# A change to a kernel

A Trainium2 kernel in raw Bass. Each change is traced through the code before it is run; then its result is given, and at the end why.

## The inputs

From the reference program:

~~~python
D_MODEL = 1024
BATCH = 1
SEQ = 512
DEPTH = 1
CHUNK = 64
GROUP_W = 512
N_GROUPS = 3
D_MIX = N_GROUPS * GROUP_W
H_A = 4
DH_A = GROUP_W // H_A
CONV_K = 4
POOL_WINDOWS = (2, 4, 8, 16)
N_POOL = len(POOL_WINDOWS)
DC_B = GROUP_W // N_POOL
H_C = 4
DH_C = GROUP_W // H_C
N_MEM = 256
EPS = 1e-6
_SIZES = (2 * GROUP_W, GROUP_W, GROUP_W, GROUP_W, 2 * H_A, GROUP_W, GROUP_W, GROUP_W, GROUP_W)
N_IN = sum(_SIZES)
_OFFS = tuple(int(v) for v in np.cumsum(_SIZES)[:-1])
SG_CHUNK = 128
SG_WIDTH = D_MODEL
SG_GROUPS = 8
SG_GROUP_DIM = SG_WIDTH // SG_GROUPS
GLA_HEADS = 4
GLA_KEY_DIM = D_MODEL // 2
GLA_VAL_DIM = D_MODEL
GLA_HEAD_K = GLA_KEY_DIM // GLA_HEADS
GLA_HEAD_V = GLA_VAL_DIM // GLA_HEADS
GLA_GATE_RANK = 16
GLA_GATE_TEMP = 16.0
GLA_CHUNK = 64
D_FF = 4 * D_MODEL
LN_EPS = 1e-5
DEEPNORM_ALPHA = (2.0 * DEPTH) ** 0.25
DEEPNORM_BETA = (8.0 * DEPTH) ** -0.25
D_IN = sum(SPLITS)
SPLIT_POINTS = [int(s) for s in np.cumsum(SPLITS)[:-1]]
def setup_inputs(seed=0):
    out = dict(first_inputs(seed))
    for name, value in second_inputs(seed + 1).items():
        if name != "x":
            out[name + "_2"] = value
    return out
def setup_inputs(seed=0):
    import zlib
    import numpy as np
    out = dict(_drawn_inputs(seed))
    spreads = {}
    factors = {'conv_b': 8.0,
     'mem_norm_g': 8.0,
     'b_in_2': 6.169,
     'sg_ln_g_2': 53.465,
     'sg_ln_b_2': 200.0,
     'sg_b_s_2': 6.223,
     'gla_w_gate2_2': 3.219,
     'gla_b_gate_2': 7.963,
     'gla_norm_g_2': 6.806,
     'ln1_b_2': 2.818,
     'ln2_b_2': 2.738,
     'pool_scale': 2.736,
     'mlstm_norm_g': 2.744}
    for name, (base, spread) in spreads.items():
        noise = np.random.default_rng([zlib.crc32(name.encode()), seed]).standard_normal(out[name].shape)
        drawn = base * np.exp(spread * noise) if base else spread * noise
        out[name] = __import__('jax').numpy.asarray(drawn.astype(out[name].dtype))
    for name, factor in factors.items():
        out[name] = (out[name] * factor).astype(out[name].dtype)
    return out
~~~

## The kernel

This version passes the check below. Parts that the changes do not touch are left out, as marked.

~~~python
import numpy as np
P = 128
S = 512
D = 1024
TT = S // P
KC = D // P
NMEM = 256
MT = NMEM // P
H = 4
GW = 512
RMS_EPS = 1e-6
LN_EPS = 1e-5
SCALE = float(P) ** -0.5
ALPHA = 2.0 ** 0.25
TEMP = 16
THIN = 16
STACK = 6 * THIN
# ... lines 18 to 20 left out
K1 = 1024
DV = 256
WARM_UP = 18
PAD = 8
# ... lines 25 to 27 left out
M1, M5, M6, M4, M3, M7, M2 = range(7)
# ... lines 29 to 36 left out
LN2_ORDER = (2, 3, 0, 1)
# ... lines 38 to 41 left out
def block_list(a):
# ... lines 43 to 67 left out
    low = 5 * D
    fm("q2", w_in2, 2 * D, D // 2)
    fm("k2", w_in2, 2 * D + D // 2, D // 2)
    tm("a_v", w_in2, D, D, (0, 1))
    fm("a_u", w_in2, 0, D)
    fm("g_a", w_in2, low + 16, D)
    fm("r", w_in2, 4 * D, D)
    fm("g_b", w_in2, low + 16 + D, D)
    fm("ff1", w_ff1, 0, 256)
    return blocks
def two_blocks(nc, a, out, x1_spill, m_spill, s_spill):
# ... lines 79 to 89 left out
    for n, (_, name, _) in enumerate(blocks):
# ... lines 91 to 96 left out
    def at(name, shape, offset, dt=f32):
        return nc.alloc_sbuf_tensor_at(name, shape, dt, offset=offset)
    def place(name, shape, dt=f32, size=4):
        n = int(np.prod(shape[1:])) * size
        t = at(name, shape, top[0], dt)
        top[0] += (n + 31) // 32 * 32
        return t
    RAW = [place(f"w_raw{i}", [P, 2048]) for i in range(2)]
    WH = [place(f"w_hi{i}", [P, 2048], f32r) for i in range(2)]
    WL = [place(f"w_lo{i}", [P, 2048], f32r) for i in range(2)]
    XS = top[0]
    top[0] += 32 * K1
    TURNED = top[0]
    TH = place("act_t_hi", [P, KC, S], f32r)
    TL = place("act_t_lo", [P, KC, S], f32r)
    A = top[0]
    top[0] += 88 * K1 + 64
    IDENT = place("ident", [P, P])
    TRIU = place("triu", [P, P])
    ONES = place("ones", [P, P])
    ROWS = place("reversed_rows", [P, 1], mybir.dt.uint32)
    VC = place("vector_columns_sb", [P, P + 2 + H + 2 * KC])
    THIN_RAW = place("thin_w_raw", [P, KC, THIN])
# ... lines 120 to 122 left out
    PINV = place("pool_edge", [P, 4, 16])
    NHALF = place("minus_half", [P, H])
    SSQ = place("mean_squares", [P, 16])
    RST = place("rstd", [P, 16])
    RTMP = place("rstd_tmp", [P, H])
    G8 = place("gates", [P, TT, 2 * H])
    LF = place("log_f", [P, TT, H])
    GT1 = place("gate_tmp", [P, TT, H])
    GG = place("i_minus_F", [P, TT, H])
    FS = place("F", [P, TT, H])
    FLOOR = place("den_floor", [P, TT, H])
    RDEN_PLACE = top[0]
    RDEN = place("den", [P, TT])
    NMR = at("minus_mean_times_rstd", [P, TT], RDEN_PLACE)
    SMX_PLACE = top[0]
    SMX = place("neg_max", [P, H])
    LNE = at("ln_epsilon", [P, 1], SMX_PLACE)
# ... lines 140 to 145 stand in the diff
    WL.append(at("w_lo2", [P, 2048], A + 48 * K1, f32r))
    WH.append(at("w_hi3_first", [P, 2048], TURNED, f32r))
    WL.append(at("w_lo3_first", [P, 2048], TURNED + 8 * K1, f32r))
# ... lines 149 to 153 left out
    MEM = at("mem", [P, MT, D], A + 32 * K1)
# ... lines 155 to 168 left out
    EE = at("decay", [P, H * S], XS)
# ... lines 170 to 172 left out
    QEC = at("q_decayed_right_halves", [P, H * S // 2], XS + 8 * K1)
    KE = at("k_decayed", [P, H * S], XS + 16 * K1)
    KEP = at("k_decayed_left_halves", [P, H * S // 2], XS + 16 * K1)
# ... lines 176 to 180 left out
    QKL = at("decayed_products", [P, H * S // 2], XS + 16 * K1)
# ... lines 182 to 184 left out
    SC = at("gla_scores", [P, H * TT, P], XS + 24 * K1)
    SCL = at("gla_scores_lo", [P, H, TT, P], XS + 24 * K1, f32r)
    RES = at("residual", [P, TT, D], A)
    XN = at("x_normed", [P, TT, D], A + 16 * K1)
    Y = at("y", [P, 12, S], A + 16 * K1)
# ... lines 190 to 200 left out
    XR = [[at(f"x_t_raw{u}{m}", [P, KC, 256], o + 8 * K1 * m) for m in range(2)] for u, o in enumerate((A + 16 * K1, A))]
    VOR = [at(f"w_vo_sums{i}", [P, 2048], o) for i, o in
           enumerate((A + 80 * K1 + 64, A + 32 * K1, A + 56 * K1, A + 64 * K1))]
    YOR = [at(f"w_out_sums{i}", [P, 2048], o) for i, o in enumerate((A + 56 * K1, A + 72 * K1))]
    VM_RAW = at("w_raw_vm0", [P, 2048], A + 64 * K1 + 64)
    VO0 = [at(f"w_vo_first_{s}", [P, 2048], XS + 8 * K1 * i, f32r) for i, s in enumerate(("hi", "lo"))]
    VOH, VOL = ([at(f"x_t_sum{i}_{s}", [P, 4, 256], o, f32r) for i, o in enumerate(places)]
                for s, places in (("hi", (XS, XS + 8 * K1, A + 76 * K1, A + 80 * K1)),
                                  ("lo", (XS + 4 * K1, XS + 12 * K1, XS + 12 * K1, A + 84 * K1))))
    FG = at("final_g_all", [P, D], A + 80 * K1 + 64)
    WG2 = at("w_gate2_repeated", [STACK, S], A + 84 * K1 + 64)
    PROB = [at(f"probs{i}", [P, H, NMEM], A + 56 * K1 + 4 * K1 * i) for i in range(2)]
    UP = at("u_padded", [P, 4, PAD + S], A + 40 * K1)
    PW = [at(f"pool_sum{i}", [P, PAD + S], A + 49 * K1 + 2560 * i) for i in range(2)]
    POOLW = at("pool_w_sb", [P, 4, P], A + 64 * K1)
    POOLWL = at("pool_w_lo", [P, 4, P], A + 64 * K1, f32r)
    POOLWH = at("pool_w_hi", [P, 4, P], A + 66 * K1, f32r)
# ... lines 218 to 223 stand in the diff
    K2 = at("k2", [P, H * S], A + 24 * K1)
    CUM = at("cum", [P, H * S], A + 32 * K1)
    V2 = at("v2", [P, TT, D], A + 40 * K1)
    V2H = at("v2_hi", [P, TT, D], A + 16 * K1, f32r)
    V2L = at("v2_lo", [P, TT, D], A + 40 * K1, f32r)
    SCH = at("gla_scores_hi", [P, H, TT, P], A + 32 * K1, f32r)
    VH = at("v_hat", [P, TT, D], A + 56 * K1)
    R = at("r_silu", [P, KC, S], A + 56 * K1)
    BV = at("b_v_all", [P, D], A + 72 * K1)
    WST = at("w_s_t", [P, 8, P], A + 72 * K1)
    BAV = at("b_av_all", [P, D], A + 76 * K1)
    BS = at("b_s_all", [P, 8, P], A + 76 * K1)
    ALT = at("a_low_t_hi_lo_hi", [STACK, S], A + 86 * K1 + 64, f32r)
    WG2S = at("w_gate2_hi_hi_lo", [STACK, S], A + 32 * K1, f32r)
    SGG = at("sg_g_all", [P, D], A + 80 * K1)
    SGB = at("sg_b_all", [P, D], A + 84 * K1)
    STATE = at("gla_state", [P, H, 256], A + 80 * K1)
    OJ = at("gla_o", [P, D], A + 84 * K1)
    L1G = at("ln1_g_all", [P, D], A + 72 * K1)
# ... lines 243 to 248 left out
    OLEFT = (XS, TURNED, TURNED + 8 * K1, TURNED + 16 * K1, XS + 24 * K1, A + 24 * K1)
    OLH, OLL = ([at(f"m_left{i}_{s}", [P, 4, 256], o + d, f32r) for i, o in enumerate(OLEFT)] for s, d in (("hi", 0), ("lo", 4 * K1)))
    OSUM = at("m_sum", [P, 4, 256], TURNED + 24 * K1)
# ... lines 252 to 257 left out
    UPH = [at(f"w_ff1_hi{i}", [P, 4, 256], o, f32r) for i, o in
           enumerate((base + 16 * K1, base + 20 * K1, base + 24 * K1, base + 28 * K1, A + 80 * K1))]
    UPL = [at(f"w_ff1_lo{i}", [P, 4, 256], o, f32r) for i, o in
           enumerate((base + 32 * K1, base + 36 * K1, base + 40 * K1, base + 44 * K1, A + 84 * K1))]
    S2 = at("hidden_sum_2", [P, QUADS, 4, 256], XS + 16 * K1)
    L2G = at("ln2_g_all", [P, D], XS + 16 * K1)
    L2B = at("ln2_b_all", [P, D], XS + 20 * K1)
    MH = [WH[0], at("w_hi3", [P, 2048], XS, f32r), WH[1]]
    ML_ = [WL[0], at("w_lo3", [P, 2048], XS + 8 * K1, f32r), WL[1]]
    MRAW = [at("w_raw2", [P, 2048], TURNED), RAW[0], RAW[1], at("w_raw3", [P, 2048], TURNED + 8 * K1)]
    MX = [TURNED + 16 * K1, A + 80 * K1, TURNED + 24 * K1, XS + 24 * K1]
    MXH = [at(f"hidden_hi{i}", [P, 4, 256], o, f32r)[:, :, :] for i, o in enumerate(MX)]
    MXL = [at(f"hidden_lo{i}", [P, 4, 256], o + 4 * K1, f32r)[:, :, :] for i, o in enumerate(MX)]
# ... lines 271 to 275 left out
    C_NORM, C_MEMN, C_CW, C_CB, C_MN, C_PS = 0, 8, 16, 48, 56, 60
# ... lines 277 to 281 left out
    with ctx:
        bank = [ctx.enter_context(nc.psum_tensor(f"bank{b}", [P, 512], f32)) for b in range(8)]
        def sem(name):
            return ctx.enter_context(nc.semaphore(name))
# ... lines 286 to 301 left out
        x_hi, x_lo = sem("x_hi_done"), sem("x_lo_done")
        bank_full = [sem(f"bank_full{b}") for b in range(8)]
        bank_free = [sem(f"bank_free{b}") for b in range(8)]
# ... lines 305 to 311 stand in the diff
                                                        ("poolw", "bv", "ws_and_bs", "sg", "w_vm0", "ln"))
        m_spilled, x1_spilled, x1_back, stored = (sem(s) for s in ("m_spilled", "x1_spilled", "x1_back", "stored"))
        ones_set, zeros_set, masks_set = (sem(s) for s in ("ones_set", "zeros_set", "masks_set"))
        squared, rstd_done = sem("squares_summed"), sem("rstd_done")
# ... lines 316 to 323 left out
        pooled, yb_done, x1_done = sem("pooled"), sem("yb_done"), sem("x1_done")
        lg_min, lg_softplus = sem("logit_min"), sem("logit_softplus")
# ... lines 326 to 333 stand in the diff
        vo_sum, vo_left_hi, vo_left_lo = (sem("x_t_sums" + s) for s in ("", "_hi", "_lo"))
# ... lines 335 to 340 stand in the diff
        turn, uses, block_done = {}, [0] * 8, {}
        def full(eng, key):
            b, u = turn[key]
            eng.wait_ge(bank_full[b], u + 1)
            return bank[b]
        def free(ins, key):
            ins.then_inc(bank_free[turn[key][0]], 1)
        def drained(eng, key):
            b, u = turn[key]
            eng.wait_ge(bank_free[b], u + 1)
# ... lines 351 to 366 left out
        WO_LEFT = (M1, M2, M5, "m0", "m1", M3, M6, M7, M4)
# ... lines 368 to 380 left out
        VO_AFTER = {GATES: (M1,), GATES + 1: (M2, M5), GATES + 2: (M3, M6), GATES + 3: (M7, M4),
# ... lines 382 to 393 left out
        def left_of(i, s):
            if i == M6:
                return S2[:, s, :, :]
            m, k = {M1: (0, 0), M5: (1, 0), M4: (1, 1), M3: (0, 0), M7: (1, 1), M2: (0, 1)}[i]
# ... lines 398 to 400 left out
        vo_w = [w.rearrange("(k c p) (n f) -> k n p c f", p=P, k=2, n=2)
                for w in (a["w_in"][0][:, 2 * GW:4 * GW], a["w_in_2"][0][:, 3 * D:4 * D])]
# ... lines 403 to 499 left out
        def _(pe):
# ... lines 501 to 533 left out
            def vo_product(i, between=None):
# ... lines 535 to 542 left out
                if m == M2: pe.wait_ge(vo_copied, 8 * u + 6)
# ... lines 544 to 707 left out
            def mlstm_sums(h):
                for b in (2, 3, 4):
                    drained(pe, ("ms", h, b))
                if h == 0:
                    for i in (M2, M7, M4):
# ... lines 713 to 761 left out
            def gate_logits():
                drained(pe, "thin_low")
                pe.wait_ge(gate2_lo, 1)
                for h in range(H):
                    dst = take(4 + h, ("lg", h))
                    give(pe.matmul(dst[:, :], WG2S[:, tile_of(h)], ALT[:, :], start=True, stop=True), ("lg", h))
# ... lines 768 to 772 left out
            def gla_pairs(level, half):
# ... lines 774 to 780 left out
                dst = take(6 + half, ("lv", level, half))
                for i in range(TT):
                    c = (half * TT + i) * P
# ... lines 784 to 790 stand in the diff
                if j == 0:
                    for h in range(H):
                        drained(pe, ("kdT", h))
                    pe.wait_ge(qcum_done, 1)
# ... lines 795 to 828 left out
            def turn_row(name, done, j):
                pe.wait_ge(done, j + 1)
                for i in range(2):
                    turn_four(lambda c: RES[:, j, tile_of(4 * i + c)], (2 if name == "x1T" else 6) + i, (name, j, i))
# ... lines 833 to 856 left out
            def w_out_products():
# ... lines 858 to 863 left out
                wo_done[M2] = wo_product(1, block_w[WO + 1], 2, onto=(vo_copied, 7))
# ... lines 865 to 1062 left out
        def _(act):
            links = [0]
            def link(ins):
                links[0] += 1
                ins.then_inc(act_chain, 1)
                act.wait_ge(act_chain, links[0])
# ... lines 1069 to 1107 left out
            def vo_first_copies():
                act.wait_ge(vo_first, 2)
                for t in range(2):
                    b = bank[VO_BANK[M1] + t]
                    act.activation(V[:, 2 + t, :, 0:P], quarters(b[:, :]), ACT.Copy).then_inc(vo_copied, 1)
                    act.activation(O[:, t, :], b[:, :], ACT.Copy, scale=-1.0).then_inc(vo_copied, 1)
                    act.activation(O[:, 2 + t, :], b[:, :], ACT.Copy, scale=-1.0).then_inc(vo_copied, 1)
# ... lines 1115 to 1140 left out
            def mean_squares(dst, src, c, before=0):
                if before:
                    act.wait_ge(squared, before)
                act.activation(dst, src, ACT.Square, scale=1 / 32, accum_out=SSQ[:, c:c + 1]).then_inc(squared, 1)
            def gates_softplus():
# ... lines 1146 to 1148 left out
                act.activation(GT1[:, :, :], GT1[:, :, :], ACT.Ln, bias=1.0).then_inc(softplus_done, 1)
            def mem_values_scaled():
                for j in range(MT):
                    drained(act, ("tm", first["vm"], j))
                    act.wait_ge(rstd_done, TT + j + 1)
                    act.activation(VM[:, j, :], VM[:, j, :], ACT.Copy, scale=RST[:, j:j + 1]).then_inc(vm_scaled, 1)
            def den_floor():
                drained(act, "m_columns")
                act.activation(FLOOR[:, :, :], FLOOR[:, :, :], ACT.Exp, scale=-1.0).then_inc(floor_done, 1)
# ... lines 1158 to 1162 left out
            def mlstm_exp(h):
                act.wait_ge(ml_arg, h + 1)
                act.activation(PP[h % 2][:, :], PP[h % 2][:, :], ACT.Exp, scale=-1.0).then_inc(ml_exp, 1)
            def softmax_exp(j):
                act.wait_ge(max_done, j + 1)
                for h in range(H):
                    b = full(act, ("cs", j, h // 2))
                    ins = act.activation(PROB[j % 2][:, h, :], b[:, (h % 2) * NMEM:(h % 2 + 1) * NMEM], ACT.Exp,
                                         bias=SMX[:, h:h + 1], scale=SCALE, accum_out=SSUM[:, h:h + 1])
# ... lines 1172 to 1180 left out
            def logits_softplus():
                for f, kw in ((ACT.Abs, None), (ACT.Exp, {"scale": -1.0}), (ACT.Ln, {"bias": 1.0})):
                    for h in range(H):
# ... lines 1184 to 1186 left out
                        ins = act.activation(b[:, :], b[:, :], f, **(kw or {"bias": col(C_GATE2 + h)}))
                        if f == ACT.Ln:
                            ins.then_inc(lg_softplus, 1)
                    if f != ACT.Ln:
                        link(ins)
# ... lines 1192 to 1198 left out
            def level_exp(l):
                act.wait_ge(lv_arg, 2 * (l + 1))
                act.activation(EE[:, :], EE[:, :], ACT.Exp, scale=1 / TEMP).then_inc(lv_exp, 1)
# ... lines 1202 to 1204 left out
            def squares_o(j):
                if j:
                    full(act, ("oT", j - 1, 1))
                for h in range(H):
                    b = full(act, ("o2", j, h // 2))
                    act.activation(OJ[:, h * DV:h * DV + DV], b[:, (h % 2) * DV:(h % 2 + 1) * DV], ACT.Square,
                                   scale=1 / 16, accum_out=SSQ[:, 10 + h:11 + h]).then_inc(squared, 1)
# ... lines 1212 to 1215 left out
            def x_chunks_hi(n):
                for c in TURN_X[n]:
                    b = full(act, ("xT", c))
                    act.activation(TH[:, c, :], b[:, :], ACT.Copy, scale=col(C_NORM + c)).then_inc(t_hi, 1)
            def side(n):
                if n in (1, 2):
                    for j in (2 * n - 2, 2 * n - 1):
                        act.wait_ge(x_in[j], 16)
                        mean_squares(XN[:, j, :], RES[:, j, :], MT + j)
                if n in (2, first["u"]):
                    i = 0 if n == 2 else 1
                    act.wait_ge(thin_in, 16 * (i + 1))
                    w = THIN_W[i][:, :, :, 0:THIN]
# ... lines 1229 to 1235 stand in the diff
                    link(act.activation(q, q, ACT.Copy, scale=SCALE))
                if n == GATES:
# ... lines 1238 to 1271 left out
                if n == LV + 2 * LEVELS - 5:
                    for half in range(2): last_level_hi(half)
# ... lines 1274 to 1286 stand in the diff
                    for h in range(H):
                        b = full(act, ("kdT", h))
                        act.activation(KDTH[:, h, :, :], quarters(b[:, :]), ACT.Copy).then_inc(split_hi, 1)
# ... lines 1290 to 1305 left out
            def drain(n):
# ... lines 1307 to 1316 left out
                if name in ("q", "k"):
                    c0 = 4 if name == "k" else 0
                    for key, c in fm:
                        b = full(act, key)
                        act.activation(QK[:, c0 + c, :], b[:, :], ACT.Identity, bias=col(C_CB + c0 + c),
                                       scale=col(C_CW + 24 + c0 + c)).then_inc(conv_first, 1)
# ... lines 1323 to 1326 left out
                to = {"u": lambda c: UP[:, c, PAD:PAD + S], "z_a": lambda c: Y[:, c, :],
                      "z_b": lambda c: Y[:, 4 + c, :], "z_c": lambda c: Y[:, 8 + c, :]}.get(name)
                if to:
                    if n == ML:
                        act.wait_ge(vo_left_lo, len(VO_LEFT))
                    for key, c in fm:
                        b = full(act, key)
                        free(act.activation(to(c), b[:, :], ACT.Silu if name[0] == "z" else ACT.Copy), key)
                        if name == "u" and c == 2: pooled_hi(1)
                        if name == "z_b" and c == 0: pooled_hi(3)
                if name in ("q2", "k2"):
                    for key, c in fm:
                        b = full(act, key)
                        if name == "q2":
                            ins = act.activation(Q2[:, c * S:c * S + S], b[:, :], ACT.Identity, bias=col(C_B2 + 16 + c), scale=SCALE)
                        else:
                            ins = act.activation(K2[:, c * S:c * S + S], b[:, :], ACT.Identity, bias=col(C_B2 + 20 + c))
# ... lines 1344 to 1349 left out
                if name in ("a_u", "g_a", "r", "g_b"):
                    for key, c in fm:
                        b = full(act, key)
                        if name == "a_u":
                            free(act.activation(U[:, c, :], b[:, :], ACT.Gelu_apprx_tanh, bias=col(C_B2 + c)), key)
                        if name == "g_a":
                            act.activation(b[:, :], b[:, :], ACT.Sigmoid, bias=col(C_B2G + c)).then_inc(ga_sig, 1)
# ... lines 1357 to 1360 left out
                        if name == "g_b":
                            act.activation(b[:, :], b[:, :], ACT.Sigmoid, bias=col(C_B2G + 8 + c)).then_inc(gb_sig, 1)
# ... lines 1363 to 1389 left out
            def w_out2_operands():
# ... lines 1391 to 1402 left out
                act.activation(WL[4][:, :], WH[4][:, :].bitcast(f32), ACT.Copy, scale=-1.0).then_inc(w2_hi, 1)
# ... lines 1404 to 1407 left out
                act.activation(W2L[:, :], W2H[:, :].bitcast(f32), ACT.Copy, scale=-1.0).then_inc(w2_hi, 1)
# ... lines 1409 to 1417 left out
            def h1_normed(j):
                act.wait_ge(centered, j + 1)
                act.activation(RES[:, j, :], RES[:, j, :], ACT.Identity, bias=NMR[:, j:j + 1],
                               scale=RST[:, j:j + 1]).then_inc(h1_done, 1)
# ... lines 1422 to 1485 left out
            def mem_chunks_hi(c0, c1, s):
                act.wait_ge(memt_in[s], 16)
                for c in range(c0, c1):
                    act.activation(MEMH[:, c, :], MEMT[:, c, :], ACT.Copy, scale=col(C_MEMN + c)).then_inc(t_hi, 1)
# ... lines 1490 to 1536 left out
            def right_hi(p):
                i, s = divmod(p, QUADS)
                if i in (M1, M3, M2):
                    act.wait_ge(quad_raw[s], 16 * (VO_LOADS[s] + 1 + (M1, M3, M2).index(i)))
# ... lines 1541 to 1570 left out
            def square_sum(q, r):
                act.wait_ge(ff1_relu, 3 * (q - 1) + r + 1)
                f = ff1_quadrant(q, *((0, 0), (1, 1), (0, 1))[r])
                act.activation(f, f, ACT.Square).then_inc(f1_done, 1)
            def square_last(q):
                act.wait_ge(last_relu, q)
                f = ff1_quadrant(q, 1, 0)
                act.activation(f, f, ACT.Square).then_inc(f1_done, 1)
# ... lines 1579 to 1614 left out
            square_sum(PAIRS - 1, 2)
            for p in range(2, PRODUCTS):
# ... lines 1617 to 1625 stand in the diff
            def link(ins):
                links[0] += 1
                ins.then_inc(dve_chain, 1)
                dve.wait_ge(dve_chain, links[0])
# ... lines 1630 to 1819 left out
            def mlstm_out(h):
# ... lines 1821 to 1842 left out
                dve.wait_ge(rstd_done, MT + TT + h + 1)
# ... lines 1844 to 1942 left out
            def products(h):
# ... lines 1944 to 1953 left out
                dve.tensor_tensor(QKP[:, :], Q2[:, c], K2[:, c], ALU.mult).then_inc(lv_qk, 1)
# ... lines 1955 to 1957 left out
            def last_level_products():
                half, left, right, view = level_views(LEVELS - 1)
                dve.wait_ge(lv_exp, LEVELS)
                to = [t[:, :].rearrange("p (b t) -> p b t", t=half) for t in (QEC, QKL)]
                dve.tensor_tensor(to[0], view(Q2)[:, :, right], view(EE)[:, :, right], ALU.mult).then_inc(lv_qk, 1)
                dve.tensor_tensor(to[1], view(K2)[:, :, left], view(EE)[:, :, left], ALU.mult).then_inc(lv_qk, 1)
# ... lines 1964 to 1971 left out
            def level_operands(l):
# ... lines 1973 to 1978 left out
                dve.tensor_tensor(QEC[:, :].rearrange("p (b t) -> p b t", t=half), view(Q2)[:, :, right], view(EE)[:, :, right],
                                  ALU.mult).then_inc(lv_qk, 1)
                keys, decays = (t[:, :].rearrange("p (c r b t) -> p r c b t", r=2, b=P // (2 * half), t=2 * half)[:, :, :, :, left]
                                for t in (K2, EE))
                to = KEP[:, :].rearrange("p (c b t) -> p c b t", b=P // (2 * half), t=2 * half)
                dve.tensor_tensor(to[:, :, :, left], keys[:, 0], decays[:, 0], ALU.mult).then_inc(lv_qk, 1)
                dve.tensor_tensor(to[:, :, ::-1, 2 * half - 1:half - 1:-1], keys[:, 1], decays[:, 1], ALU.mult).then_inc(lv_qk, 1)
            def diagonal_merge(h):
# ... lines 1987 to 1991 left out
                to = SC[:, h * TT:h * TT + TT, :].rearrange("p (c r) t -> p c (r t)", r=2)
                free(dve.copy_predicated(to, mask, b[:, :].rearrange("p (c t) -> p c t", c=TT // 2)), ("lv", -1, h))
            def level_merge(l, pair):
# ... lines 1995 to 2005 left out
                to = tiles.rearrange("p c t -> p (c t)").rearrange("p (c b t) -> p c b t", c=TT, t=2 * half)[:, :, :, right]
                mask = MASK[:, l, :].rearrange("p (b t) -> p b t", t=2 * half)[:, :, right]
# ... lines 2008 to 2014 stand in the diff
                cum = CUM[:, :].rearrange("p (c t) -> p c t", t=P)
# ... lines 2016 to 2023 stand in the diff
                dve.wait_ge(chunk_hi, 2 * j + 2)
                lower(SCL[:, :, j, :], scores_of(j), SCH[:, :, j, :]).then_inc(chunk_lo, 1)
# ... lines 2026 to 2031 left out
            def gla_norm(j):
                dve.wait_ge(rstd_done, MT + TT + H + TT + TT + j + 1)
                for i in range(2):
                    b = full(dve, ("o2", j, i))
                    free(dve.tensor_tensor(OJ[:, 512 * i:512 * i + 512].rearrange("p (a b) -> p a b", a=2),
                                           b[:, :].rearrange("p (a b) -> p a b", a=2),
# ... lines 2038 to 2044 stand in the diff
                        if j == 0:
                            ins = dve.tensor_copy(STATE[:, h, :], src)
                        else:
# ... lines 2048 to 2068 left out
            def half_stats(src, j, i):
                return dve.bn_stats(BN[:, j, i, :], src[:, j, 512 * i:512 * i + 512])
            def mean_var(j):
                return dve.bn_aggr(MV[:, j, :], BN[:, j, :, :].rearrange("p a b -> p (a b)"))
            def v_norm(j):
                dve.wait_ge(av_gelu, TT + j + 1)
                half_stats(VH, j, 0)
                link(half_stats(VH, j, 1))
                mean_var(j).then_inc(ln_var, 1)
                dve.wait_ge(sg_in, 32)
                dve.wait_ge(ln_var, j + 1)
                dve.scalar_tensor_tensor(VH[:, j, :], VH[:, j, :], MV[:, j, 0:1], SGG[:, :], ALU.subtract,
                                         ALU.mult).then_inc(v_centered, 1)
                dve.wait_ge(v_centered, j + 1)
                dve.wait_ge(rstd_done, MT + TT + H + TT + j + 1)
                dve.scalar_tensor_tensor(VH[:, j, :], VH[:, j, :], RST[:, j:j + 1], SGB[:, :], ALU.mult,
# ... lines 2085 to 2091 left out
            def sg_gate(i):
                if i == 0:
                    dve.wait_ge(ws_in, 32)
                for g in (2 * i, 2 * i + 1):
                    drained(dve, fm_key("a_u", g))
                    b = full(dve, ("sg", g))
                    link(dve.tensor_tensor(quarters(b[:, :]), quarters(b[:, :]),
# ... lines 2099 to 2105 left out
            def side(n):
                if n in (1, 2):
                    for j in (2 * n - 2, 2 * n - 1):
                        dve.wait_ge(rstd_done, j + 1)
                        dve.tensor_scalar(XN[:, j, :], RES[:, j, :], RST[:, MT + j:MT + j + 1], None, ALU.mult).then_inc(x_normed, 1)
# ... lines 2111 to 2115 left out
                if n == GATES:
                    x_t_raw(0, 1)
                    x_t_raw(0, 0)
                    b, r = full(dve, "thin_gates"), slice(0, 2 * THIN)
# ... lines 2120 to 2129 stand in the diff
                if n == GATES + 1:
                    dve.wait_ge(ident_in, 16)
                    for j in range(MT):
                        dve.wait_ge(rstd_done, TT + j + 1)
                        dve.tensor_scalar(MROWS[:, j, :], IDENT[:, :], RST[:, j:j + 1], None, ALU.mult).then_inc(mem_diagonals, 1)
# ... lines 2135 to 2219 left out
            def row_stats(j, half):
                if j >= 2 and half == 1: dve.wait_ge(vo_added, WO2_ADDS + WO2_PART[P7] + j - 1)
                ins = half_stats(RES, j, half)
                if half == (1 if j < 2 else 0):
                    link(ins)
                    mean_var(j).then_inc(ln_var, 1)
            def h1_times_g(j):
                if j == 0: dve.wait_ge(ln_in, 16)
                full(dve, ("h1T", j, 1))
                dve.tensor_tensor(RES[:, j, :], RES[:, j, :], L1G[:, :], ALU.mult).then_inc(h1_done, 1)
# ... lines 2230 to 2414 left out
            def x1_scale(j):
                dve.wait_ge(fg_wg2_in, 16 * (1 + STACK // THIN))
                dve.wait_ge(rstd_done, MT + TT + H + j + 1)
                r = RES[:, j, :]
                dve.scalar_tensor_tensor(r, r, RST[:, 6 + j:7 + j], FG[:, :], ALU.mult, ALU.mult).then_inc(x1_done, 1)
# ... lines 2420 to 2503 left out
            def squares(m):
# ... lines 2505 to 2548 left out
            def rows(m, n, t):
                return RES[:, 2 * m + t, 512 * n:512 * n + 512]
            def fold(i, t, *quadrants):
                key = ("ff2", i, t)
                b = full(dve, key)
                for m, n, op in quadrants:
                    ins = dve.tensor_tensor(rows(m, n, t), rows(m, n, t), b[:, :], op)
                free(ins, key)
                drained(dve, key)
            def fold_one(t):
                key = ("ff2", M1, t)
# ... lines 2560 to 2565 left out
            def last_stats(j, n):
                link(half_stats(RES, j, n))
                mean_var(j).then_inc(ln_var, 1)
            def last_norm(j, parts=1):
                r = LN2_ORDER.index(j)
                dve.wait_ge(ln_in, 16 * (3 + TT))
                dve.wait_ge(ln_var, 2 * TT + r + 1)
                dve.scalar_tensor_tensor(RES[:, j, :], RES[:, j, :], MV[:, j, 0:1], L2G[:, :], ALU.subtract,
                                         ALU.mult).then_inc(centered, 1)
                dve.wait_ge(centered, TT + r + 1)
                dve.wait_ge(rstd_done, MT + TT + H + 4 * TT + r + 1)
                link(dve.reciprocal(RST[:, j:j + 1], RST[:, j:j + 1]))
                for i in range(parts):
                    h = slice(i * D // parts, (i + 1) * D // parts)
                    dve.scalar_tensor_tensor(RES[:, j, h], RES[:, j, h], RST[:, j:j + 1], L2B[:, h], ALU.mult,
                                             ALU.add).then_inc(h2_done, 1)
            up_sums(1)
            left_sums()
            up_lo_of(1)
            left_sum_lo(SAL[2][:, :, :], turned(H1T, 1, 1), SAH[2][:, :, :], 1)
            up_sums(2)
# ... lines 2587 to 2594 left out
            for g in range(FF1_PRODUCTS):
# ... lines 2596 to 2604 left out
                if g == 6: squares(0)
                if g == 8: squares(1)
# ... lines 2607 to 2613 left out
            for p in range(2, PRODUCTS):
# ... lines 2615 to 2623 left out
                if i == M6 and s >= 2:
                    sum_four(s)
                    fold(M5, s - 2, (1, 1, ALU.add))
                if i == M4 and s >= 2: fold(M6, s - 2, (0, 1, ALU.add))
                if i == M4 and s >= 2: sum_three(s - 2)
                if i == M3 and s < 2: sum_three(s + 2)
                if i == M3 and s >= 2: fold(M4, s - 2, (1, 0, ALU.add))
                if i == M7 and s >= 2:
                    fold(M3, s - 2, (0, 1, ALU.add))
                    half_stats(RES, s - 2, 1)
            for t in range(2):
                fold(M7, t, (1, 0, ALU.subtract), (1, 1, ALU.add))
                half_stats(RES, 2 + t, 0)
# ... lines 2637 to 2646 stand in the diff
            def link(ins):
                links[0] += 1
                ins.then_inc(pool_chain, 1)
                pool.wait_ge(pool_chain, links[0])
            def rstd(dst, src, w, mean, eps):
                if roots[0]:
                    pool.wait_ge(rstd_done, roots[0])
                roots[0] += 1
                link(pool.tensor_scalar(RTMP[:, 0:w], src, mean, eps, ALU.mult, ALU.add))
                pool.tensor_tensor(dst, RTMP[:, 0:w], NHALF[:, 0:w], ALU.pow).then_inc(rstd_done, 1)
# ... lines 2657 to 2660 left out
            link(pool.memset(NHALF[:, :], -0.5))
            for i, c in enumerate((2, 3, 4, 5, 0, 1)):
                pool.wait_ge(squared, i + 1)
                rstd(RST[:, c:c + 1], SSQ[:, c:c + 1], 1, 1.0, RMS_EPS)
# ... lines 2665 to 2677 left out
            for h in range(H):
                pool.wait_ge(ml_ss, h + 1)
                rstd(RST[:, 10:14], SSQ[:, 10:14], 4, 1 / P, RMS_EPS)
# ... lines 2681 to 2693 left out
            load_all(BV[:, :], a["b_in_2"][0, 3 * D:4 * D], bv_in)
            for j in range(TT):
                pool.wait_ge(squared, MT + TT + j + 1)
                rstd(RST[:, 6 + j:7 + j], SSQ[:, 6 + j:7 + j], 1, 1.0, RMS_EPS)
            pool.wait_ge(x1_done, TT)
            pool.dma_start(x1_spill.rearrange("(j p) n -> p j n", p=P), RES[:, :, :]).then_inc(x1_spilled, 16)
            pool.memset(LNE[:, :], LN_EPS).then_inc(ones_set, 1)
# ... lines 2701 to 2707 left out
            load_all(BAV[:, :], a["b_in_2"][0, D:2 * D], bv_in)
# ... lines 2709 to 2716 left out
            for j in range(TT):
                pool.wait_ge(ln_var, j + 1)
                rstd(RST[:, j:j + 1], MV[:, j, 1:2], 1, 1.0, LN_EPS)
# ... lines 2720 to 2737 left out
            pool.dma_start(RES[:, :, :], x1_spill.rearrange("(j p) n -> p j n", p=P)).then_inc(x1_back, 16)
# ... lines 2739 to 2743 left out
            for j in range(TT):
# ... lines 2745 to 2747 left out
                pool.wait_ge(ln_var, TT + j + 1)
                rstd(RST[:, j:j + 1], MV[:, j, 1:2], 1, 1.0, LN_EPS)
                pool.wait_ge(rstd_done, roots[0])
                pool.tensor_scalar(NMR[:, j:j + 1], MV[:, j, 0:1], RST[:, j:j + 1], -1.0, ALU.mult, ALU.mult).then_inc(centered, 1)
            for j in range(TT):
                pool.wait_ge(h1_done, TT + j + 1)
                pool.dma_start(RES[:, j, :], a["ln1_b_2"][0].partition_broadcast(P), accum_op=ALU.add).then_inc(ln_in, 16)
# ... lines 2755 to 2768 left out
        def _(sp):
# ... lines 2770 to 2780 left out
            def load_x(j):
                sp.dma_start(RES[:, j, :], a["x"][0, j * P:j * P + P, :]).then_inc(x_in[j], 16)
# ... lines 2783 to 2811 left out
            sp.wait_ge(vo_lo, vo_count(M2))
            sp.dma_start(four_chunks(VOR[1]), vo_w[0][1, 1]).then_inc(quad_raw[1], 16)
            for n in range(GATES + 3, ff1_0):
                if n == WO + 2:
# ... lines 2816 to 2819 left out
                    for i in range(STACK // THIN):
                        sp.dma_start(WG2[THIN * i:THIN * (i + 1), :], a["gla_w_gate2_2"][0]).then_inc(fg_wg2_in, 16)
# ... lines 2822 to 2876 left out
            for i, j in enumerate(LN2_ORDER[:-1]):
                sp.wait_ge(h2_done, i + 1)
                sp.dma_start(out[0, j * P:j * P + P, :], RES[:, j, :]).then_inc(stored, 16)
            j = LN2_ORDER[-1]
            for i in range(2):
                sp.wait_ge(h2_done, TT + i)
                h = slice(i * D // 2, (i + 1) * D // 2)
                sp.dma_start(out[0, j * P:j * P + P, h], RES[:, j, h]).then_inc(stored, 16)
# ... lines 2885 to 2923 left out
~~~

## The check

Each version is built for the chip and then run in the instruction-level simulator with its race detector on. The run must end, and the outputs must be finite and agree with the reference within bounds. A version can fail by a data race, a semaphore race, a deadlock, NaN or inf, wrong values, a read of memory that it has not written, or a refusal by the build. The simulator fills memory that was never written with NaN and refuses most reads of bytes that still belong to an earlier tile.

## Change 1, to the kernel above

~~~diff
--- before.py
+++ after.py
@@ -140,6 +140,7 @@
     SSUM = place("row_sum", [P, H])
     BN = place("bn", [P, TT, 2, 6])
     MV = place("mean_var", [P, TT, 2])
+    LH = place("last_half_moments", [P, 8])
     ETOT = place("exp_total", [P, H * TT])
     assert top[0] <= 229344, top[0]
     WH.append(at("w_hi2", [P, 2048], A + 40 * K1, f32r))
@@ -218,6 +219,7 @@
     UPD = at("pooled_hi", [P, 4, S], XS + 24 * K1, f32r)
     UPDL = at("pooled_lo", [P, 4, PAD + S], A + 40 * K1, f32r)
     SINK = at("squares_sink", [P, D], A + 68 * K1)
+    SINK_LAST = at("last_squares_sink", [P, 512], TURNED)
     U = at("u_gelu", [P, KC, S], A)
     WSR = at("w_s_by_source", [P, 8, P], A)
     Q2 = at("q2", [P, H * S], A + 16 * K1)
@@ -305,7 +307,7 @@
         ident_in, columns_in, tables_in, thin_in, fg_wg2_in = (
             sem(s + "_in") for s in ("ident", "columns", "tables_and_masks", "thin", "fg_and_wg2"))
         thin_hi, thin_lo = sem("thin_hi"), sem("thin_lo")
-        gate2_hi, gate2_lo, low_hi = sem("w_gate2_hi"), sem("w_gate2_lo"), sem("a_low_hi")
+        low_hi, gate2_lo = sem("w_gate2_then_a_low_hi"), sem("w_gate2_lo")
         mem_in, mb_in = [sem(f"mem_in{j}") for j in range(MT)], sem("m_all_in")
         x_in = [sem(f"x_in{j}") for j in range(TT)]
         poolw_in, bv_in, ws_in, sg_in, vm0_loaded, ln_in = (sem(s + "_in") for s in
@@ -326,8 +328,7 @@
         lv_arg, lv_exp, lv_qk = sem("level_arg"), sem("level_exp"), sem("level_operands")
         av_gelu, v_centered, vhat_done, ga_sig, gb_sig = (sem(s) for s in
                                                           ("av_gelu", "v_centered", "vhat_done", "ga_sigmoid", "gb_sigmoid"))
-        qc_exp, qcum_done, kd_arg, kd_exp, kd_done, etot_done = (sem("gla_" + s) for s in
-                                                                ("qcum_exp", "qcum", "kdec_arg", "kdec_exp", "kdec", "exp_total"))
+        gla_exps, qcum_done, kd_arg = (sem("gla_" + s) for s in ("total_queries_keys_exp", "qcum", "kd_arg_then_done"))
         split_hi, chunk_hi, chunk_lo = sem("q_c_probs_t_pooled_and_kdec_t_hi"), sem("gla_chunk_hi"), sem("gla_chunk_lo")
         m_ready = sem("m_ready")
         vo_hi, vo_lo = (sem("w_vo_" + s) for s in ("hi", "lo"))
@@ -335,6 +336,7 @@
         xr_done = sem("x_t_raw_done")
         vo_first, vo_copied, vo_added, o_done = (sem("vo_" + s) for s in ("first_product", "first_copied", "part_added", "o_sigmoid"))
         centered = sem("ln_centered")
+        last_sum, last_moments, last_shift, last_squares = (sem("last_tile_" + s) for s in ("sum", "half_moments", "shift", "squares"))
         ln_var, h1_done, h2_done, f1_done = sem("ln_var"), sem("h1_done"), sem("h2_done"), sem("f1_done")
         pool_chain, dve_chain, act_chain = sem("pool_chain"), sem("dve_chain"), sem("act_chain")
         block = ctx.enter_context(nc.Block())
@@ -784,7 +786,7 @@
                     last = pe.matmul(dst[:, tile_of(i)], KEP[:, c:c + P], QEC[:, c:c + P], start=True, stop=True)
                 give(last, ("lv", level, half))
             def kdec_turn():
-                pe.wait_ge(kd_done, 1)
+                pe.wait_ge(kd_arg, 2)
                 for h in range(H):
                     turn_four(lambda j: KE[:, h * S + j * P:h * S + j * P + P], 2 + h, ("kdT", h))
             def gla_out(j):
@@ -1229,7 +1231,7 @@
                     act.activation(w, THIN_RAW[:, :, :].unsqueeze(2).to_broadcast(w.shape), ACT.Copy).then_inc(thin_hi, 1)
                 if n == LOW:
                     act.wait_ge(fg_wg2_in, 16 * (1 + STACK // THIN))
-                    act.activation(WG2S[:, :], WG2[:, :], ACT.Copy).then_inc(gate2_hi, 1)
+                    act.activation(WG2S[:, :], WG2[:, :], ACT.Copy).then_inc(low_hi, 1)
                     b = full(act, "thin_low")
                     act.activation(ALT[:, :], b[0:STACK, :], ACT.Identity, bias=VC[0:STACK, C_LOW:C_LOW + 1]).then_inc(low_hi, 1)
                     q = VC[:, C_B2 + 16:C_B2 + 20]
@@ -1274,13 +1276,13 @@
                 if n == GO - 3:
                     act.wait_ge(lv_qk, LAST_LEVEL + 6)
                     act.activation(ETOT[:, :], CUM[:, :].rearrange("p (c t) -> p c t", t=P)[:, :, P - 1], ACT.Exp,
-                                   scale=1 / TEMP).then_inc(etot_done, 1)
-                    act.activation(EE[:, :], CUM[:, :], ACT.Exp, scale=1 / TEMP).then_inc(qc_exp, 1)
+                                   scale=1 / TEMP).then_inc(gla_exps, 1)
+                    act.activation(EE[:, :], CUM[:, :], ACT.Exp, scale=1 / TEMP).then_inc(gla_exps, 1)
                 if n == GO - 2:
                     act.wait_ge(kd_arg, 1)
-                    act.activation(EE[:, :], EE[:, :], ACT.Exp, scale=1 / TEMP).then_inc(kd_exp, 1)
+                    act.activation(EE[:, :], EE[:, :], ACT.Exp, scale=1 / TEMP).then_inc(gla_exps, 1)
                 if n == GO - 1:
-                    act.wait_ge(kd_done, 1)
+                    act.wait_ge(kd_arg, 2)
                     chunk_split(0)
                     act.wait_ge(x1_spilled, 16 * 3)
                     chunk_split(1)
@@ -1617,9 +1619,19 @@
                 left_hi(p)
                 right_hi(p)
             act.wait_ge(ones_set, 3)
-            for i, j in enumerate(LN2_ORDER):
+            def last_root(j):
+                act.wait_ge(last_moments, 1)
+                act.wait_ge(last_sum, 1)
+                act.activation(SINK_LAST[:, :], RES[:, j, 0:512], ACT.Square, bias=LH[:, 2:3], accum_out=LH[:, 6:7]).then_inc(last_squares, 1)
+                link(act.activation(LH[:, 4:5], LH[:, 5:6], ACT.Square, scale=1 / D, bias=LH[:, 3:4]))
+                act.activation(LH[:, 4:5], LH[:, 4:5], ACT.Identity, scale=-1.0, bias=LH[:, 1:2]).then_inc(last_shift, 1)
+                act.wait_ge(last_shift, 1)
+                act.wait_ge(last_squares, 1)
+                act.activation(RST[:, j:j + 1], LH[:, 6:7], ACT.Sqrt, scale=1 / D, bias=LH[:, 4:5]).then_inc(rstd_done, 1)
+            for i, j in enumerate(LN2_ORDER[:-1]):
                 act.wait_ge(ln_var, 2 * TT + i + 1)
                 act.activation(RST[:, j:j + 1], MV[:, j, 1:2], ACT.Sqrt, bias=LNE[:, :]).then_inc(rstd_done, 1)
+            last_root(LN2_ORDER[-1])
         @block.vector
         def _(dve):
             links = [0]
@@ -2008,7 +2020,7 @@
                 free(dve.copy_predicated(to, mask.unsqueeze(1).to_broadcast([P, TT, 2 * nb, half]),
                                          b[:, :].rearrange("p (c b t) -> p c b t", c=TT, t=half)), ("lv", l, pair))
             def q_cum():
-                dve.wait_ge(qc_exp, 1)
+                dve.wait_ge(gla_exps, 2)
                 dve.tensor_tensor(QE[:, :], Q2[:, :], EE[:, :], ALU.mult).then_inc(qcum_done, 1)
             def k_dec_arg():
                 dve.wait_ge(qcum_done, 1)
@@ -2016,8 +2028,8 @@
                 dve.tensor_tensor(EE[:, :].rearrange("p (c t) -> p c t", t=P), cum[:, :, P - 1:P].to_broadcast([P, H * TT, P]),
                                   cum, ALU.subtract).then_inc(kd_arg, 1)
             def k_dec():
-                dve.wait_ge(kd_exp, 1)
-                dve.tensor_tensor(KE[:, :], K2[:, :], EE[:, :], ALU.mult).then_inc(kd_done, 1)
+                dve.wait_ge(gla_exps, 3)
+                dve.tensor_tensor(KE[:, :], K2[:, :], EE[:, :], ALU.mult).then_inc(kd_arg, 1)
             def chunk_split(j):
                 dve.wait_ge(chunk_hi, 2 * j + 1)
                 lower(V2L[:, j, :], V2[:, j, :], V2H[:, j, :]).then_inc(chunk_lo, 1)
@@ -2038,7 +2050,7 @@
                                            RST[:, 10 + 2 * i:12 + 2 * i].unsqueeze(2).to_broadcast([P, 2, DV]),
                                            ALU.mult), ("o2", j, i))
                 if j < TT - 1:
-                    dve.wait_ge(etot_done, 1)
+                    dve.wait_ge(gla_exps, 1)
                     for h in range(H):
                         b = full(dve, ("kv", j, h // 2))
                         src = b[:, (h % 2) * DV:(h % 2 + 1) * DV]
@@ -2120,10 +2132,10 @@
                     free(dve.tensor_scalar(GATES_T[:, :], b[r, :], VC[r, C_BG:C_BG + 1], None, ALU.add), "thin_gates")
                 if n == LOW:
                     r = slice(4 * THIN, 6 * THIN)
-                    dve.wait_ge(gate2_hi, 1)
+                    dve.wait_ge(low_hi, 1)
                     lower(WG2S[r, :], WG2[r, :], WG2S[r, :]).then_inc(gate2_lo, 1)
                     b, r = full(dve, "thin_low"), slice(2 * THIN, 4 * THIN)
-                    dve.wait_ge(low_hi, 1)
+                    dve.wait_ge(low_hi, 2)
                     free(dve.scalar_tensor_tensor(ALT[r, :], b[r, :], VC[r, C_LOW:C_LOW + 1], ALT[r, :].bitcast(f32),
                                                   ALU.add, ALU.subtract), "thin_low")
                     x_t_raw(1, 1)
@@ -2637,10 +2649,26 @@
                 last_stats(2 + t, 1)
             last_norm(2)
             last_norm(3)
-            for t in range(2):
-                fold(M2, t, (0, 0, ALU.add))
-                last_stats(t, 0)
-                last_norm(t, t + 1)
+            def last_half_moments(j):
+                link(dve.bn_aggr(LH[:, 0:2], BN[:, j, 1, :]))
+                dve.tensor_scalar(LH[:, 1:2], LH[:, 1:2], 0.5, LN_EPS, ALU.mult, ALU.add)
+                dve.tensor_scalar(LH[:, 3:4], LH[:, 0:1], -0.5, None, ALU.mult)
+                dve.tensor_scalar(LH[:, 7:8], LH[:, 0:1], 0.5, None, ALU.mult)
+                dve.tensor_scalar(LH[:, 2:3], LH[:, 0:1], -1.0, None, ALU.mult).then_inc(last_moments, 1)
+                dve.wait_ge(last_moments, 1)
+            def last_fold(j):
+                key = ("ff2", M2, 1)
+                b = full(dve, key)
+                r = RES[:, j, 0:512]
+                free(dve.scalar_tensor_tensor(r, r, 1.0, b[:, :], ALU.mult, ALU.add, accum_out=LH[:, 5:6]).then_inc(last_sum, 1), key)
+                dve.wait_ge(last_sum, 1)
+                dve.tensor_scalar(MV[:, j, 0:1], LH[:, 5:6], 1 / D, LH[:, 7:8], ALU.mult, ALU.add).then_inc(ln_var, 1)
+            fold(M2, 0, (0, 0, ALU.add))
+            last_stats(0, 0)
+            last_norm(0)
+            last_half_moments(1)
+            last_fold(1)
+            last_norm(1, 2)
         @block.gpsimd
         def _(pool):
             links, roots = [0], [0]
~~~

### Trace

1. The hunks in the diff's order.
 - `LH` is placed, [P, 8] fp32, 32 bytes per partition.
 - `SINK_LAST`, [P, 512] fp32, 2 KiB, goes at TURNED.
 - `gate2_hi` is folded into `low_hi`.
 - `etot_done`, `qc_exp` and `kd_exp` become `gla_exps`. `kd_done` becomes a second count of `kd_arg`.
 - Four semaphores are added: `last_sum`, `last_moments`, `last_shift`, `last_squares`.
 - PE `kdec_turn` waits `kd_arg` 2. ACT's LOW, GO-3, GO-2 and GO-1 sites are renumbered.
 - ACT's final root loop covers three tiles, and `last_root(1)` handles the fourth.
 - DVE's `q_cum`, `k_dec`, `gla_norm` and LOW sites are renumbered.
 - The DVE tail is rewritten for tile 1 with `last_half_moments` and `last_fold`. This touches RES[:, 1, :], BN, LH, MV and the bank of ("ff2", M2, 1).

2. `low_hi`. ACT's copy of WG2 to WG2S gives 1, then the ALT activation gives 2. DVE waits 1 before `lower(WG2S[r...])` and 2 before the ALT subtraction. Could the ALT increment meet the first wait? Both increments come from ACT, whose queue is strict FIFO by the Trainium skill's "PSUM — Partial Sum Buffer", so 1 always means the WG2S copy. This closes.

3. `gla_exps`. ETOT gives 1 and the EE exponential gives 2, both at GO-3. The third comes at GO-2 after `kd_arg` 1. DVE waits 1 for ETOT, 2 in `q_cum` and 3 in `k_dec`. All three increments are ACT's, in program order, so each value names one instruction.

4. `kd_arg`. DVE's subtraction gives 1. `k_dec` gives 2, only after `gla_exps` 3, and that follows ACT's wait on 1. ACT at GO-1 and PE in `kdec_turn` wait 2, the old `kd_done`. Is there a cycle? The chain runs arg (1), exp (3), product (2), turn, all forward. No deadlock arises here.

5. Space and new memory. `LH` adds 32 bytes, and the total cannot be formed because placements are left out. `SINK_LAST` overlays `w_raw2` and `m_left1`, both at TURNED. Could one of them still be read when ACT writes the sink? ACT waits `last_sum` 1, which DVE gives after `full(dve, ("ff2", M2, 1))`. M2 is the last product in the order M1, M5, M6, M4, M3, M7, M2, and matmuls complete in program order, so the operands built from that region have been consumed. Nothing printed reads TURNED later.

6. Arithmetic for tile 1, with m1, v1 the moments of columns 512:1024.
 - BN[:, 1, 1, :] is written by `half_stats(RES, s - 2, 1)` under M7 at s = 3. Later linked DVE instructions complete before `bn_aggr` reads it.
 - LH1 becomes 0.5·v1 + eps, LH3 is -0.5·m1, LH7 is 0.5·m1, LH2 is -m1.
 - `last_fold` sums columns 0:512 to S0 in LH5. MV0 = S0/1024 + 0.5·m1, the full mean.
 - ACT: LH6 = sum (x - m1)², LH4 = (S0/1024 - 0.5·m1)², then LH4 = -LH4 + LH1. The root takes LH6/1024 + LH4, which is the variance about m1 less the squared shift, plus eps. The formula is right.

7. Who writes each LH column before its read? LH1 is rewritten after the linked `bn_aggr`. LH2, LH3, LH7 and LH1 precede `last_moments`, carried by the last of them. LH5 precedes `last_sum`; LH6 precedes `last_squares`; LH4 is protected by `link` and then `last_shift`. Every column is written under its own name first.

8. Operands and counts of the tail. The fold has one PSUM input and fp32 SBUF output, legal for DVE. It carries both `last_sum` and the bank's free increment; the printed lines show no limit against that. ACT waits `ln_var` 9, 10, 11 for tiles 2, 3, 0. The new `tensor_scalar` on MV gives the twelfth, which `last_norm(1, 2)` awaits as 2·4 + 3 + 1 = 12. `rstd_done` still receives four roots, the fourth from `last_root`.

9. RES[:, 1, 0:512] against its new reader. ACT now issues `act.activation(SINK_LAST[:, :], RES[:, j, 0:512], ACT.Square, ...)`, incrementing `last_squares`, once `last_sum` is 1. Before the change ACT read only MV and `LNE` here. Which wait holds DVE from overwriting RES until this read ends?
 - After `last_sum`, DVE issues the MV write, then enters `last_norm(1, 2)`.
 - Its waits are `ln_in` 16·(3+TT), from DMA, and `ln_var` 12, given by DVE's own MV write.
 - Next comes `dve.scalar_tensor_tensor(RES[:, j, :], RES[:, j, :], MV[:, j, 0:1], L2G[:, :], ALU.subtract, ALU.mult)`, writing all 1024 columns of tile 1, the 512 being squared included.
 - The wait on `rstd_done`, which would cover ACT's chain, stands after this instruction and after the wait on `centered`.
 - `last_squares` is waited on only by ACT. No DVE wait before the centring depends on the Square.

10. Could `ln_in` order it by chance? It counts loads of normalisation parameters and row adds. The 16·7 needed is complete apart from the last root, and ACT's Square is the first ACT instruction of that tail with no increment feeding a DMA. DVE and ACT have separate streams. From `last_sum` = 1 they run ACT's 512-element Square beside DVE's one-column MV op and then the full-row centring, so the two overlap in time as well. Early overwriting would put (x - mean)·g into the sum of squares, but the missing order itself comes first.

11. The other tail uses hold. RST[:, 1:2] is read by the reciprocal after `rstd_done`, and the two half stores still follow `h2_done`. Tile 0 keeps its old path: its root reads only MV and `LNE`, and its RES row has no ACT reader.

12. Weighing. The renamed counters are sound, the sink's overlay is closed by `last_sum`, and the variance formula is exact. The in-place centring of RES[:, 1, :] by DVE is unordered with ACT's Square over RES[:, 1, 0:512], on every schedule. The forecast is that the race detector reports this write against the read before any output comparison matters.

Verdict before the run: it fails with a data race (chance of passing: 4 in 100).

### Result

The version was refused by the build.

~~~text
AssertionError: I-9942: 2 semaphore updates (last_tile_sum, bank_free3) on one instruction; bass accepts 1. The compiler would reject bank_free3. Put bank_free3 on a later instruction.
  line 1635, in two_blocks: @block.vector
  line 2670, in _: last_fold(1)
  line 2663, in last_fold: free(dve.scalar_tensor_tensor(r, r, 1.0, b[:, :], ALU.mult, ALU.add, accum_out=LH[:, 5:6]).then_inc(last_sum, 1), key)
  line 349, in free: ins.then_inc(bank_free[turn[key][0]], 1)
~~~

## Trying a fix

The build counts two semaphore updates on one instruction: in `last_fold` the `scalar_tensor_tensor` gets `.then_inc(last_sum, 1)`, and `free(...)` around it adds `ins.then_inc(bank_free[turn[key][0]], 1)`, here `bank_free3`. One is accepted. Change 1 added the first; step 8 let the pair pass. A repair needs one completion signal for the bank, for ACT and for DVE's own read of `LH[:, 5:6]`. The bank's count already marks that completion, so `drained` with the same key serves both and `last_sum` goes. A later instruction could carry `bank_free3`, but would add work. No other printed added line carries two. Step 9's race is also real: DVE must be ordered behind ACT's Square before centring `RES[:, 1, :]` in place, so a wait for `last_squares` goes in too.

~~~diff
--- before.py
+++ after.py
@@ -337,5 +337,5 @@
         vo_first, vo_copied, vo_added, o_done = (sem("vo_" + s) for s in ("first_product", "first_copied", "part_added", "o_sigmoid"))
         centered = sem("ln_centered")
-        last_sum, last_moments, last_shift, last_squares = (sem("last_tile_" + s) for s in ("sum", "half_moments", "shift", "squares"))
+        last_moments, last_shift, last_squares = (sem("last_tile_" + s) for s in ("half_moments", "shift", "squares"))
         ln_var, h1_done, h2_done, f1_done = sem("ln_var"), sem("h1_done"), sem("h2_done"), sem("f1_done")
         pool_chain, dve_chain, act_chain = sem("pool_chain"), sem("dve_chain"), sem("act_chain")
@@ -1622,5 +1622,5 @@
             def last_root(j):
                 act.wait_ge(last_moments, 1)
-                act.wait_ge(last_sum, 1)
+                drained(act, ("ff2", M2, 1))
                 act.activation(SINK_LAST[:, :], RES[:, j, 0:512], ACT.Square, bias=LH[:, 2:3], accum_out=LH[:, 6:7]).then_inc(last_squares, 1)
                 link(act.activation(LH[:, 4:5], LH[:, 5:6], ACT.Square, scale=1 / D, bias=LH[:, 3:4]))
@@ -2661,7 +2661,8 @@
                 b = full(dve, key)
                 r = RES[:, j, 0:512]
-                free(dve.scalar_tensor_tensor(r, r, 1.0, b[:, :], ALU.mult, ALU.add, accum_out=LH[:, 5:6]).then_inc(last_sum, 1), key)
-                dve.wait_ge(last_sum, 1)
+                free(dve.scalar_tensor_tensor(r, r, 1.0, b[:, :], ALU.mult, ALU.add, accum_out=LH[:, 5:6]), key)
+                drained(dve, key)
                 dve.tensor_scalar(MV[:, j, 0:1], LH[:, 5:6], 1 / D, LH[:, 7:8], ALU.mult, ALU.add).then_inc(ln_var, 1)
+                dve.wait_ge(last_squares, 1)
             fold(M2, 0, (0, 0, ALU.add))
             last_stats(0, 0)
~~~

The fold keeps one update, and its bank count holds both readers until the row and `LH[:, 5:6]` are written. ACT's Square needs only `last_moments` and that count, both given before DVE's new wait, so no cycle forms, and centring then follows the read. The space total with `LH` and the sum semantics of `accum_out` in `scalar_tensor_tensor` remain unproven by the printed lines, though allocation asserted nothing before the message. A pass is likely. Chance of passing: 83 in 100.

The patched version passed the check.

The run confirms that the two faults together are gone; the patched version was not run on a chip. The patch cures the refusal and keeps the change. The `last_squares` wait, proven by no run alone, orders the centring after the Square; it could stand in `last_norm` only under a test for the last tile, since the earlier calls would otherwise wait for a count that is not given until later. "remain unproven" is false of the space total: `assert top[0] <= 229344` passed before the refusal. "needs only" leaves out `ones_set` and the earlier `ln_var` waits.

## Why change 1 failed

A compute instruction like this `scalar_tensor_tensor` may carry one semaphore update; the limit comes from the build's own message. Two meanings of one completion therefore have to share a count, or one of them goes on a later instruction. Before the change, `fold` gave its instruction only the increment of `free(ins, key)`, and its later reader on DVE waited through `drained(dve, key)`, which kept these lines within the limit.

On a chip. The build refuses this version, so no program exists and nothing reaches a chip.

The trace in hindsight. The forecast was wrong: the build refused the version, and no race report was reached. Step 8 came to the exact line and noted that it "carries both `last_sum` and the bank's free increment". It then closed with "the printed lines show no limit against that", so a missing prohibition served as proof. The printed `fold` attaches one increment through the same helper, and that contrast called for the builder's limit to be treated as open.

Step 12 then ranked the race first, although a build refusal precedes any race report.

The race in step 9 follows from the code, but no run showed it. In the patched version DVE waits for `last_squares` before it enters `last_norm(1, 2)`, so the centring in place comes after ACT's read. The counts of steps 3, 4 and 8 hold on recounting.

To carry over. Where a change chains `.then_inc` inside a helper such as `free` or `give`, expand the helper and count the semaphore updates on that one instruction; the build message here states that bass accepts 1.
